# A change to a kernel

A Trainium2 kernel in Tile for eight cores. Each change is traced through the code before it is run; then its result is given, and at the end why.

## The inputs

From the reference program:

~~~python
D_MODEL = 1024
BATCH = 1
SEQ = 256
DEPTH = 2
HEAD_DIM = 64
D_MIX = D_MODEL
DN_HEADS = 6
DN_WIDTH = DN_HEADS * HEAD_DIM
FX_HEADS = 6
FX_WIDTH = FX_HEADS * HEAD_DIM
POOL_GROUPS = 4
POOL_WIDTH = D_MIX - DN_WIDTH - FX_WIDTH
POOL_GROUP_DIM = POOL_WIDTH // POOL_GROUPS
POOL_WINDOWS = (2, 4, 8, 16)
CONV_WIDTH = 4
DN_CHUNK = 64
FX_BLOCK = 128
D_FF = 2816
N_EXPERTS = 8
TOP_K = 2
D_FF_EXPERT = 1536
N_DENSE = (DEPTH + 1) // 2
N_MOE = DEPTH // 2
EPS = 1e-6
N_IN = 4 * DN_WIDTH + 2 * DN_HEADS + 3 * FX_WIDTH + FX_HEADS + POOL_WIDTH
kernel_name = 'hybrid_deltanet_fox_pool_moe'
F32 = jnp.float32
_drawn_inputs = setup_float32
def setup_float32(seed: int = 0) -> dict:
    key = jax.random.key(0)
    ks = list(jax.random.split(key, 32))
    counter = [0]
    def nk():
        counter[0] += 1
        return ks[counter[0] - 1]
    def nrm(shape, scale):
        return scale * jax.random.normal(nk(), shape, F32)
    def gain(shape):
        return 1.0 + nrm(shape, 0.05)
    L = DEPTH
    x = nrm((BATCH, SEQ, D_MODEL), 1.0)
    norm1 = gain((L, D_MODEL))
    w_in = nrm((L, D_MODEL, N_IN), D_MODEL ** -0.5)
    dn_conv = nrm((L, CONV_WIDTH, 3 * DN_WIDTH), CONV_WIDTH ** -0.5)
    dn_a_log = jnp.log(jax.random.uniform(nk(), (L, DN_HEADS), F32, 1.0, 16.0))
    dt0 = jnp.exp(jax.random.uniform(nk(), (L, DN_HEADS), F32, math.log(1e-3), math.log(1e-1)))
    dn_dt_bias = dt0 + jnp.log(-jnp.expm1(-dt0))
    dn_onorm = gain((L, HEAD_DIM))
    fx_qnorm = gain((L, HEAD_DIM))
    fx_knorm = gain((L, HEAD_DIM))
    fx_f_bias = 2.0 + nrm((L, FX_HEADS), 0.5)
    pool_w = nrm((L, POOL_GROUPS, POOL_GROUP_DIM, POOL_GROUP_DIM), POOL_GROUP_DIM ** -0.5)
    pool_scale = 1.0 + nrm((L, POOL_WIDTH), 0.1)
    w_out = nrm((L, D_MIX, D_MODEL), 0.5 * D_MIX ** -0.5)
    norm2 = gain((L, D_MODEL))
    ffn_gate = nrm((N_DENSE, D_MODEL, D_FF), D_MODEL ** -0.5)
    ffn_up = nrm((N_DENSE, D_MODEL, D_FF), D_MODEL ** -0.5)
    ffn_down = nrm((N_DENSE, D_FF, D_MODEL), 0.5 * D_FF ** -0.5)
    router = nrm((N_MOE, D_MODEL, N_EXPERTS), D_MODEL ** -0.5)
    moe_gate = nrm((N_MOE, N_EXPERTS, D_MODEL, D_FF_EXPERT), D_MODEL ** -0.5)
    moe_up = nrm((N_MOE, N_EXPERTS, D_MODEL, D_FF_EXPERT), D_MODEL ** -0.5)
    moe_down = nrm((N_MOE, N_EXPERTS, D_FF_EXPERT, D_MODEL), 0.5 * D_FF_EXPERT ** -0.5)
    return {'x': x, 'norm1': norm1, 'w_in': w_in, 'dn_conv': dn_conv, 'dn_a_log': dn_a_log,
            'dn_dt_bias': dn_dt_bias, 'dn_onorm': dn_onorm, 'fx_qnorm': fx_qnorm, 'fx_knorm': fx_knorm,
            'fx_f_bias': fx_f_bias, 'pool_w': pool_w, 'pool_scale': pool_scale, 'w_out': w_out,
            'norm2': norm2, 'ffn_gate': ffn_gate, 'ffn_up': ffn_up, 'ffn_down': ffn_down,
            'router': router, 'moe_gate': moe_gate, 'moe_up': moe_up, 'moe_down': moe_down}
def setup_float32(seed=0):
    import zlib
    import numpy as np
    out = dict(_drawn_inputs(seed))
    spreads = {}
    factors = {'fx_qnorm': 3.781, 'fx_knorm': 3.669}
    for name, (base, spread) in spreads.items():
        noise = np.random.default_rng([zlib.crc32(name.encode()), seed]).standard_normal(out[name].shape)
        drawn = base * np.exp(spread * noise) if base else spread * noise
        out[name] = __import__('jax').numpy.asarray(drawn.astype(out[name].dtype))
    for name, factor in factors.items():
        out[name] = (out[name] * factor).astype(out[name].dtype)
    return out
def setup_inputs():
    return {k: jnp.asarray(v).astype(jnp.bfloat16) for k, v in setup_float32(0).items()}
~~~

## The kernel

This version passes the check below. Parts that the changes do not touch are left out, as marked.

~~~python
import contextlib
import concourse.bass as bass
from concourse import mybir
F32 = mybir.dt.float32
BF = mybir.dt.bfloat16
I32 = mybir.dt.int32
AF = mybir.ActivationFunctionType
OP = mybir.AluOpType
AX = mybir.AxisListType
ET = mybir.EngineType
GROUPS = [list(range(8))]
AX8 = ("core_a", "core_b", "hbm")
EPS = 1e-6
NEG = -1.0e30
CLAMP = 40.0
LNEXP = "natural_log_exp_and_others"
def input_shard_spec():
    return {
        "w_out": (None, None, AX8),
        "ffn_gate": (None, None, AX8),
        "ffn_up": (None, None, AX8),
        "ffn_down": (None, AX8, None),
        "router": (None, AX8, None),
        "moe_gate": (None, AX8, None, None),
        "moe_up": (None, AX8, None, None),
        "moe_down": (None, AX8, None, None),
    }
def kernel(tc, ins, outs):
    nc = tc.nc
    with (
        tc.sbuf_pool(name="const", bufs=1) as cp,
        tc.sbuf_pool(name="work", bufs=1) as wp,
        tc.psum_pool(name="psum", bufs=2) as pp,
        nc.allow_low_precision("bf16 operands with fp32 accumulation"),
    ):
        with tc.manual_schedule(engines={ET.PE, ET.Activation, ET.DVE, ET.Pool}):
            _body(tc, nc, ins, outs[0], cp, wp, pp)
def _body(tc, nc, ins, out, cp, wp, pp):
    V, A, G, PE, SP = nc.vector, nc.scalar, nc.gpsimd, nc.tensor, nc.sync
    mm = PE.matmul
    def ct(shape, dt, name):
        return cp.tile(shape, dt, name=name)
    def wt(shape, dt, name, bufs=1):
        return wp.tile(shape, dt, name=name, tag=name, bufs=bufs)
    def ps(tag, shape, dt=F32):
        return pp.tile(shape, dt, name="ps_" + tag, tag=tag, bufs=1 if tag in ("c0", "c1") else 2)
    def rng(v, lo, hi):
        return nc.s_assert_within(v, lo, hi, skip_runtime_bounds_check_because="function of the core index in range(8)")
    def off(eng):
        pid = eng.partition_id()
        is6 = rng(eng.snap((pid * 43) >> 8), 0, 1)
        is7 = rng(eng.snap((pid + 1) >> 3), 0, 1)
        h = rng(eng.snap(pid - is6 - is7), 0, 5)
        return pid, is6, is7, h
    def spin(n, rhs=None, tag="pj"):
        w = 512 if rhs is None else 256
        p = ps(tag, [128, 512])
        for i in range(n):
            mm(p[:, 0:w], lhsT=warm[:, 0:128], rhs=warm[:] if rhs is None else rhs,
               start=True, stop=True)
# ... lines 61 to 66 left out
    xtok = cp.tile([128, 2, 1024], BF, name="xtok", tag="ag", bufs=3)
# ... lines 68 to 71 left out
    for l in range(2):
        W3.append(cp.tile([128, 8, 3, 128], BF, name=f"W3_{l}", tag=f"W3_{l}"))
# ... lines 74 to 76 left out
    def load_wab(l, e):
        e.dma_start(out=wab[:, l, :, 0:12], in_=wv[l][:, :, 1536:1548])
        e.dma_start(out=wab[:, l, :, 12:18], in_=wv[l][:, :, 2700:2706])
# ... lines 80 to 83 left out
    def load_pb3():
      for j, nm in enumerate(("dn_dt_bias", "dn_a_log", "fx_f_bias")):
        SP.dma_start(out=pb3[64:70, j, :], in_=ins[nm].rearrange("l h -> (l h)").unsqueeze(0).to_broadcast([6, 12]))
    pid, is6, is7, h = off(SP)
    def load_w3(l, b):
        if b == 0:
            o1 = h * 64 + is6 * (2706 - 320) + is7 * 128
            o2 = h * 64 + 1548 + is6 * (2770 - 1868) + is7 * 128
        else:
            o1 = h * 64 + 384 * b
            o2 = h * 64 + 1548 + 384 * b
        SP.dma_start(out=W3[l][:, :, b, 0:64], in_=wv[l][:, :, bass.ds(rng(SP.snap(o1), 0, 2898), 64)])
        SP.dma_start(out=W3[l][:, :, b, 64:128], in_=wv[l][:, :, bass.ds(rng(SP.snap(o2), 0, 2898), 64)])
    def load_w4(l):
        SP.dma_start(out=W4[l][:, :, 0:64], in_=wv[l][:, :, bass.ds(h * 64 + 1152, 64)])
# ... lines 99 to 104 left out
    G.memset(stag[:], 0.0)
    G.memset(stag[0:4, 0:64], 1.0)
    SP.dma_start(out=stag[0:2, 64:128], in_=ins["fx_qnorm"][:, :])
    SP.dma_start(out=stag[2:4, 64:128], in_=ins["fx_knorm"][:, :])
    SP.dma_start(out=stag[4:6, 0:64], in_=ins["dn_onorm"][:, :])
    SP.dma_start(out=stag[6:8, :], in_=ins["pool_scale"][:, bass.ds(is7 * 128, 128)])
    SP.dma_start(out=stag[8:10, :], in_=ins["norm1"][:, bass.ds(pid * 128, 128)])
    SP.dma_start(out=stag[10:12, :], in_=ins["norm2"][:, bass.ds(pid * 128, 128)])
    pw0 = ct([128, 2, 64], BF, "pw0")
    SP.dma_start(out=pw0[:], in_=ins["pool_w"][:, bass.ds(is7 * 2, 2)].rearrange("l g c d -> (g c) l d"))
    Wrb = ct([128, 8], BF, "Wrb")
    SP.dma_start(out=Wrb[:], in_=ins["router"][0])
    Wo = ct([128, 2, 8, 128], BF, "Wo")
    def load_wo(l):
        wo = ins["w_out"][l]
        SP.dma_start(out=Wo[0:64, l, 0:6, :], in_=wo[0:384, :].rearrange("(k p) c -> p k c", p=64))
        SP.dma_start(out=Wo[64:128, l, 0:6, :], in_=wo[384:768, :].rearrange("(k p) c -> p k c", p=64))
        SP.dma_start(out=Wo[:, l, 6:8, :], in_=wo[768:1024, :].rearrange("(k p) c -> p k c", p=128))
    load_wo(0)
    Wg = ct([128, 8, 352], BF, "Wg")
    Wu = ct([128, 8, 352], BF, "Wu")
    Wd = ct([128, 3, 1024], BF, "Wd")
    SP.dma_start(out=Wg[:], in_=ins["ffn_gate"][0].rearrange("(k p) c -> p k c", p=128))
    SP.dma_start(out=Wu[:], in_=ins["ffn_up"][0].rearrange("(k p) c -> p k c", p=128))
    SP.dma_start(out=Wd[:, 0:2, :], in_=ins["ffn_down"][0, 0:256, :].rearrange("(k p) c -> p k c", p=128))
    SP.dma_start(out=Wd[0:96, 2, :], in_=ins["ffn_down"][0, 256:352, :])
    load_wab(1, SP)
    load_w4(1)
    for b in (1, 0, 2):
        load_w3(1, b)
    load_wo(1)
    Mg = ct([128, 8, 1536], BF, "Mg")
    Mu = ct([128, 8, 1536], BF, "Mu")
    Md = ct([128, 12, 1024], BF, "Md")
    mg = ins["moe_gate"][0, 0].rearrange("(k p) c -> p k c", p=128)
    mu = ins["moe_up"][0, 0].rearrange("(k p) c -> p k c", p=128)
    md = ins["moe_down"][0, 0].rearrange("(k p) c -> p k c", p=128)
    def load_moe(k):
        SP.dma_start(out=Mg[:, k:k + 2, :], in_=mg[:, k:k + 2, :])
        SP.dma_start(out=Mu[:, k:k + 2, :], in_=mu[:, k:k + 2, :])
    SP.dma_start(out=Mg[:, 0:2, :], in_=mg[:, 0:2, :])
    def load_moe_mid():
        V.memset(Mg[0:1, 2:6:2, 0:1], 0.0)
        V.memset(Mu[0:1, 2:6:2, 0:1], 0.0)
        load_moe(2)
        load_moe(4)
    def load_moe_rest():
        V.memset(Mg[0:1, 6, 0:1], 0.0)
        V.memset(Mu[0:1, 0:8:6, 0:1], 0.0)
        V.memset(Md[0:1, 0:12:4, 0:1], 0.0)
        SP.dma_start(out=Mu[:, 0:2, :], in_=mu[:, 0:2, :])
        load_moe(6)
        for k in range(0, 12, 4):
            SP.dma_start(out=Md[:, k:k + 4, :], in_=md[:, k:k + 4, :])
    spin(5)
    io_i = ct([128, 128], F32, "io_i")
    G.iota(io_i[:], pattern=[[1, 128]], base=0, channel_multiplier=0, allow_small_or_imprecise_dtypes=True)
    io_p = ct([128, 1], I32, "io_p")
    G.iota(io_p[:], pattern=[[0, 1]], base=0, channel_multiplier=1)
    epst = ct([128, 1], F32, "epst")
    G.memset(epst[:], EPS)
    R = slice(64, 70)
    clampt = ct([128, 1], F32, "clampt")
    G.memset(clampt[:], CLAMP)
    e6 = ct([70, 6], F32, "e6")
    G.memset(e6[R, :], 1.0)
    G.affine_select(out=e6[R, :], in_=e6[R, :], pattern=[[-1, 6]], compare_op=OP.is_equal,
                    fill=0.0, base=0, channel_multiplier=1)
    keep = ct([70, 256], BF, "keep")
    G.memset(keep[R, :], 1.0)
    TLF = ct([128, 128], F32, "TLF")
    xrow = ct([128, 3, 256], F32, "xrow")
    bcol = ct([128, 1], F32, "bcol")
    G.memset(bcol[:], 0.0)
    for t in (TLF,):
        G.memset(t[:], 0.0)
        G.memset(t[R, :], 1.0)
    onesr = ct([128, 128], F32, "onesr")
    G.memset(onesr[:], 1.0 / (16 * 1024))
    onesh = ct([128, 128], BF, "onesh")
    G.memset(onesh[:], 1.0 / (16 * 1024))
    tab = ct([128, 4, 8], F32, "tab")
    G.memset(tab[:], 0.0)
    G.memset(tab[:, 0, 0:6], 1.0)
    G.memset(tab[64:128, 1, :], 1.0)
    G.memset(tab[:, 1, 7:8], 1.0)
    G.memset(tab[:, 2, 7:8], 1.0)
    G.memset(tab[64:128, 3, 7:8], 1.0)
    bd = ct([128, 128], BF, "bd")
    G.memset(bd[:], 0.0)
    G.memset(bd[0:64, 0:64], 1.0)
    G.memset(bd[64:128, 64:128], 1.0 / 64)
    bd2 = ct([64, 64], BF, "bd2")
    G.memset(bd2[:], 1.0 / 64)
    G.memset(xrow[:], 0.0)
    ones16 = ct([128, 16], BF, "ones16")
    G.memset(ones16[:], 1.0)
    io_pf = ct([128, 1], F32, "io_pf")
    V.tensor_copy(io_pf[:], io_p[:])
    ident = ct([128, 128], BF, "ident")
    V.tensor_scalar(ident[:], io_i[:], io_pf[:], None, OP.is_equal)
    identf = ct([128, 128], F32, "identf")
    V.tensor_scalar(identf[:], io_i[:], io_pf[:], None, OP.is_equal)
    jb = ct([128, 8], I32, "jb")
    jf = ct([128, 8], F32, "jf")
    for i, sh in enumerate((1, 4)):
        V.tensor_scalar(jb[:, i:i + 1], io_p[:], sh, None, OP.arith_shift_right)
    V.tensor_copy(jf[:, 0:2], jb[:, 0:2])
    def rsqrt(o, i, scale=1.0, post=-0.5):
        A.activation(o, i, AF.Ln, bias=epst[0:o.shape[0], :], scale=scale)
        A.activation(o, o, AF.Exp, scale=post)
    xT0 = cp.tile([128, 8, 256], BF, name="xT0", tag="ag", bufs=3)
    lmask = ct([128, 3, 128], BF, "lmask")
    for i, b in enumerate((2, 16)):
        vi = wt([128, 128], F32, "vi", 2)
        G.iota(vi[:], pattern=[[1, 128 // b], [0, b]], base=0, channel_multiplier=0,
               allow_small_or_imprecise_dtypes=True)
        G.tensor_scalar(lmask[:, 2 - 2 * i, :], vi[:], jf[:, i:i + 1], None, OP.is_equal)
    gT = ct([128, 8], F32, "gT")
    pg0 = ps("pj", [128, 8], BF)
    PE.transpose(pg0[:], stg0[:], ident[0:8, 0:8])
    V.tensor_copy(gT[:], pg0[:])
    junk = cp.tile([128, 8, 128], BF, name="junk", tag="agh", bufs=4)
    ss0 = ct([128, 2], F32, "ss0")
    for b in range(2):
        A.activation(junk[:].rearrange("p a b -> p (a b)"), xtok[:, b, :], AF.Square, accum_out=ss0[:, b:b + 1])
    rsqrt(ss0[:], ss0[:], 1.0 / 1024)
    stgA = ct([24, 64], BF, "stgA")
    for q, tag in enumerate(("c0", "c1", "fx", "pj")):
        if q == 2:
            V.tensor_copy(stgA[:], stga[:, bass.ds(hv * 64, 64)])
        px = ps(tag, [128, 2, 256], BF)
        for b in range(2):
            for k in range(2):
                PE.transpose(px[:, k, 128 * b:128 * b + 128],
                             xtok[:, b, (2 * q + k) * 128:(2 * q + k + 1) * 128], ident[:])
        for k in range(2):
            kk = 2 * q + k
            if kk not in (5, 7):
                V.tensor_scalar(xT0[:, kk, :], px[:, k, :], gT[:, kk:kk + 1], None, OP.mult)
            else:
                A.activation(xT0[:, kk, :], px[:, k, :], AF.Copy, scale=gT[:, kk:kk + 1])
    def w4_cols(l):
        for j, (c0, s0) in enumerate(((hv, 0), (hv + 6, 1), (hv + 12, 2))):
            V.tensor_copy(W4[l][:, :, 64 + s0:70:3], wab[:, l, :, bass.ds(c0, 1)].to_broadcast([128, 8, 2]))
    cdiag = ct([64, 24, 64], BF, "cdiag")
    sA_ = ct([64, 24], F32, "sA_")
    def conv_cols():
        p = ps("sx", [64, 24], BF)
        PE.transpose(p[:], stgA[:], ident[0:24, 0:24])
        return p
    def conv_diags(l):
        for b in (1, 0, 2):
            conv_diag(l, b)
    def conv_diag(l, b):
        r = b * 8 + l * 4
        t = l * 12 + b
        G.tensor_tensor(cdiag[:, r:r + 4, :], ident[0:64, 0:64].unsqueeze(1).to_broadcast([64, 4, 64]),
                        sA_[:, t:t + 10:3].unsqueeze(2).to_broadcast([64, 4, 64]), OP.mult)
    pcc = conv_cols()
    spin(2)
    dg = wt([128, 2, 128], F32, "dg")
    for b in range(2):
        V.tensor_scalar(dg[:, b, :], identf[:], ss0[:, b:b + 1], 16.0 * 1024, OP.mult, OP.mult)
    V.tensor_copy(sA_[:], pcc[:])
    conv_diag(0, 1)
    w4_cols(0)
    def ecol(i):
        return e6[R, i:i + 1]
    rc_ = ct([70, 16], F32, "rc_")
    def rcol(i):
        return rc_[R, i:i + 1]
    V.tensor_tensor(rcol(0), ecol(0), ecol(3), OP.add)
    V.tensor_tensor(rcol(1), ecol(1), ecol(4), OP.add)
    V.tensor_scalar(rcol(2), rcol(0), 2.0, -1.0, OP.mult, OP.add)
    V.tensor_scalar(rcol(3), rcol(1), -1.0, 1.0, OP.mult, OP.add)
    V.scalar_tensor_tensor(rcol(10), ecol(2), -1.0, ecol(5), OP.mult, OP.subtract)
    V.tensor_scalar(rcol(8), ecol(0), -1.0, None, OP.mult)
    V.tensor_copy(rcol(9), ecol(3))
    V.tensor_tensor(rcol(15), ecol(3), ecol(4), OP.add)
    V.tensor_copy(bcol[R, :], ecol(4))
    fb = ct([70, 1], F32, "fb")
    V.tensor_tensor(fb[R, :], ecol(5), ecol(4), OP.subtract)
    mP = ct([128, 128], BF, "mP")
    mF = ct([128, 128], BF, "mF")
    sel = ct([128, 4], F32, "sel")
    hsel = sel[:, 0:1]
    psel = ct([128, 1], F32, "psel")
    nhsel = ct([128, 1], F32, "nhsel")
    def scan_consts():
        V.tensor_scalar(mP[:], io_i[:], io_pf[:], NEG, OP.is_lt, OP.mult)
        V.tensor_scalar(keep[R, :], keep[R, :], rcol(3), None, OP.mult)
    def sel_consts():
        V.tensor_copy(sel[:], tab[:, :, bass.ds(pidv, 1)].rearrange("p a o -> p (a o)"))
    def attn_consts():
        V.tensor_scalar(psel[:], hsel, -1.0, 1.0, OP.mult, OP.add)
        V.tensor_scalar(nhsel[:], hsel, -0.5, None, OP.mult)
        V.tensor_scalar(mF[:], io_i[:], io_pf[:], NEG, OP.is_gt, OP.mult)
    def more_consts():
        V.tensor_scalar(TLF[R, :], TLF[R, :], ecol(5), None, OP.mult)
    pr0 = ps("fx", [128, 256])
    for b in range(2):
        mm(pr0[:, 128 * b:128 * b + 128], lhsT=onesr[:], rhs=dg[:, b, :], start=True, stop=True)
    r0 = wt([128, 256], F32, "r")
    A.copy(r0[:], pr0[:])
    def first_r():
        return r0
    win = ct([128, 1], F32, "win")
    ic16 = ct([128, 16], F32, "ic16")
    icnt = ct([128, 256], F32, "icnt")
    pt6 = ct([70, 6], F32, "pt6")
    ea = ct([70, 2], F32, "ea")
    def head_params():
        V.tensor_copy(pt6[R, :], pb3[R, :, :].rearrange("p j (l h) -> p (j l) h", l=2)[:, :, bass.ds(hv, 1)].rearrange("p a o -> p (a o)"))
        V.tensor_scalar(rc_[R, 4:6], pt6[R, 0:2], rcol(0), None, OP.mult)
        V.scalar_tensor_tensor(rc_[R, 4:6], pt6[R, 4:6], rcol(10), rc_[R, 4:6], OP.mult, OP.add)
        A.activation(ea[R, :], pt6[R, 2:4], AF.Exp)
    def window():
        V.tensor_scalar(win[:], sel[:, 1:2], 2.0, 2.0, OP.mult, OP.add)
        V.scalar_tensor_tensor(win[:], sel[:, 2:3], 4.0, win[:], OP.mult, OP.add)
        V.scalar_tensor_tensor(win[:], sel[:, 3:4], 8.0, win[:], OP.mult, OP.add)
    def counts():
        V.tensor_scalar(ic16[:], io_i[:, 0:16], 1.0, win[:], OP.add, OP.min)
        V.reciprocal(ic16[:], ic16[:])
    def rscales(l):
        G.tensor_scalar(rcol(11 + l), ea[R, l:l + 1], ecol(0), -1.0, OP.mult, OP.mult)
        G.tensor_scalar(rcol(6 + l), ea[R, l:l + 1], ecol(3), -1.0, OP.mult, OP.mult)
        G.tensor_tensor(rcol(6 + l), rcol(6 + l), fb[R, :], OP.add)
    def masks():
        G.tensor_tensor(lmask[:, 1, :], lmask[:, 0, :], lmask[:, 2, :], OP.subtract)
        same16 = wt([128, 128], BF, "same16")
        G.tensor_copy(same16[:], lmask[:, 0, :])
        G.tensor_tensor(lmask[:, 0, :], ident[:], lmask[:, 2, :], OP.subtract)
        G.tensor_scalar(lmask[:, 2, :], same16[:], -1.0, 1.0, OP.mult, OP.add)
    sT = ct([128, 12], F32, "sT")
    pls_ = ct([128, 2], F32, "pls_")
    onq = ct([64, 2], F32, "onq")
    res0 = ct([128, 256], F32, "res0")
    pw = ct([128, 2, 128], BF, "pw")
    def pool_consts():
        G.tensor_copy(icnt[:], ic16[:, 15:16].to_broadcast([128, 256]))
        G.tensor_copy(icnt[:, 0:16], ic16[:])
    def late_params():
        p = ps("sx", [128, 12], BF)
        PE.transpose(p[:], stag[0:12, :], ident[0:12, 0:12])
        A.copy(sT[:], p[:])
        G.tensor_scalar(sT[:, 0:2], sT[:, 0:2], 0.125, None, OP.mult)
        G.tensor_scalar(onq[:], sT[0:64, 4:6], hsel[0:64, :], None, OP.mult)
        G.tensor_scalar(pls_[:], sT[:, 6:8], psel[:], None, OP.mult)
    def residual():
        pidp = PE.partition_id()
        pr = ps("c0", [128, 256])
        for b in range(2):
            mm(pr[:, b * 128:(b + 1) * 128], lhsT=xtok[:, b, bass.ds(pidp * 128, 128)], rhs=ident[:],
               start=True, stop=True)
        A.copy(res0[:], pr[:])
    io1 = ct([128, 128], F32, "io1")
    tri = ct([128, 128], BF, "tri")
    onesb = ct([128, 128], BF, "onesb")
    Wr = ct([128, 8], F32, "Wr")
    def moe_consts():
        G.tensor_scalar(io1[:], io_i[:], 1.0, None, OP.add)
        G.tensor_scalar(tri[:], io_i[:], io_pf[:], None, OP.is_ge)
        G.memset(onesb[:], 1.0)
        G.tensor_copy(Wr[:], Wrb[:])
    def exchange(sends, name):
        with multi([d for d, *_ in sends]) as send:
            for d, src, kind, pat in sends:
                send(d, src, kind, pat)
    @contextlib.contextmanager
    def multi(dsts):
        with tc.collective(replica_groups=GROUPS, shared_outs=[d[:] for d in dsts], sems=len(dsts)) as cc:
            sems, pend = list(cc.sems), []
            def send(d, src, kind, pat):
                sem = sems.pop(0)
                inc = cc.remote_dma_broadcast_einops(d[:], src, remote_sem=sem, **{kind: pat})
                pend.append((sem, inc, d))
            def wait():
                for sem, inc, d in pend:
                    cc.wait_inc(sem, inc, acquire=[d[:]])
                pend.clear()
            send.wait = wait
            yield send
            wait()
    def agtile(name):
        return cp.tile([128, 8, 256], BF, name=name, tag="ag", bufs=3)
    def allgather(src, name):
        dst = agtile(name)
        exchange([(dst, src, "repeat", "R p f -> S p R f")], name)
        return dst
    def share_x(res, gcol, name):
        xs = wt([128, 256], BF, "xs")
        V.tensor_scalar(xs[:], res[:], gcol, None, OP.mult)
        sq = wt([128, 256], BF, "sqs")
        A.activation(sq[:], res[:], AF.Square)
        p = ps("fx", [16, 256])
        mm(p[:], lhsT=ones16[:], rhs=sq[:], start=True, stop=True)
        ssr = wt([16, 256], BF, "ssr")
        V.tensor_copy(ssr[:], p[:])
        spin(3)
        spin(8, xs[:])
        dst = agtile(name)
        ssa = wt([128, 256], BF, "ssa")
        exchange([(dst, xs[:], "repeat", "R p f -> S p R f"),
                  (ssa, ssr[:], "repeat", "R p f -> S (R p) f")], name)
        return dst, ssa
    def row_rms(ssa):
        p = ps("fx", [128, 256])
        mm(p[:], lhsT=onesh[:], rhs=ssa[:], start=True, stop=True)
        r = wt([128, 256], F32, "r")
        rsqrt(r[:], p[:])
        return r
    D = slice(0, 64)
    H = slice(64, 128)
    JB = ((0, 256, 0), (256, 128, 128))
    def mixer(l, xT, rfun):
        pad = wt([128, 3, 260], BF, "pad")
        G.memset(pad[:, :, 0:4], 0.0)
        t4 = wt([70, 256], F32, "t4")
        rx = wt([70, 256], F32, "rx")
        ra = wt([70, 256], F32, "ra")
        sz = wt([64, 256], F32, "sz")
        gz = wt([64, 256], F32, "gz")
        qk = wt([128, 2, 256], BF, "qk")
        vT = wt([128, 256], BF, "vT")
        val = wt([70, 256], F32, "val")
        XR, XL, XLb = (xrow[:, i, :] for i in range(3))
        pj = {}
        def proj(b, tag):
            pj[b] = ps(tag, [128, 256])
            for k in range(8):
                mm(pj[b][:], lhsT=W3[l][:, k, b, :], rhs=xT[:, k, :], start=(k == 0), stop=(k == 7))
        def scaled(b):
            V.tensor_tensor(pad[:, b, 4:260], pj[b][:], r[:], OP.mult)
        pc = {}
        sk = wt([64, 256], F32, "sk")
        sv = wt([64, 256], F32, "sv")
        sq = wt([64, 256], F32, "sq")
        def conv(b, tag):
            pc[b] = ps(tag, [64, 256])
            for tau in range(4):
                mm(pc[b][:], lhsT=cdiag[:, b * 8 + l * 4 + tau, :], rhs=pad[D, b, 1 + tau:257 + tau],
                   start=(tau == 0), stop=(tau == 3))
        def sig(t, i, src=None):
            A.activation(t, t if src is None else src, AF.Ln if i == 1 else AF.Exp, **(
                dict(bias=1.0) if i == 1 else dict(scale=-1.0)))
        def clamped(t, b):
            V.tensor_scalar(t, pc[b][:], -CLAMP, None, OP.max)
        pj[1] = ps("pj", [128, 256])
        for k in range(8):
            if l and k == 4:
                r = rfun()
            mm(pj[1][:], lhsT=W3[l][:, k, 1, :], rhs=xT[:, k, :], start=(k == 0), stop=(k == 7))
        if l == 0:
            r = rfun()
        if l == 0:
            head_params()
        scaled(1)
        G.tensor_copy(qk[H, 1, :], pad[H, 1, 4:260])
        if l == 0:
            conv_diag(0, 0)
            rscales(0)
            conv_diag(0, 2)
            scan_consts()
        p4 = ps("pj", [70, 256])
        for k in range(8):
            mm(p4[:], lhsT=W4[l][:, k, :], rhs=xT[:, k, :], start=(k == 0), stop=(k == 7))
        V.tensor_tensor(t4[:], p4[:], r[0:70, :], OP.mult)
        ra_ops = [(lambda: A.activation(ra[R, :], t4[R, :], AF.Abs, scale=rcol(2), bias=rcol(4 + l))),
                  (lambda: A.activation(ra[R, :], ra[R, :], AF.Exp, scale=-1.0)),
                  (lambda: A.activation(ra[R, :], ra[R, :], AF.Ln, bias=1.0))]
        conv(1, "fx")
        if l == 0:
            sel_consts()
        clamped(sk[:], 1)
        V.tensor_scalar(rx[R, :], t4[R, :], rcol(2), rcol(4 + l), OP.mult, OP.add)
        for i, f in enumerate(ra_ops):
            f()
            sig(sk[:], i)
        if l:
            load_moe_rest()
        proj(0, "c0")
        if l == 0:
            masks()
            attn_consts()
        scaled(0)
        proj(2, "c1")
        conv(0, "sx")
        if l == 0:
            late_params()
        sqk = wt([128, 2, 256], BF, "sqk")
        rn = wt([128, 2, 256], F32, "rn")
        qn = wt([128, 2, 256], BF, "qn")
        A.activation(sq[:], pc[0][:], AF.Relu, bias=clampt[D, :])
        spin(2, tag="c0")
        V.scalar_tensor_tensor(rx[R, :], rx[R, :], 0.0, ra[R, :], OP.max, OP.add)
        V.tensor_tensor(qk[D, 1, :], sk[:], pc[1][:], OP.mult)
        V.tensor_tensor(sqk[:, 1, :], qk[:, 1, :], qk[:, 1, :], OP.mult)
        pn1 = ps("pj", [128, 256])
        mm(pn1[:], lhsT=bd[:], rhs=sqk[:, 1, :], start=True, stop=True)
        rsqrt(rn[:, 1, :], pn1[:])
        V.tensor_tensor_scan(val[R, :], keep[R, :], rx[R, :], 0.0, OP.mult, OP.add)
        G.tensor_copy(qk[H, 0, :], pad[H, 0, 4:260])
        G.tensor_scalar(sz[:], t4[D, :], -CLAMP, None, OP.max)
        V.tensor_scalar(XR[R, :], val[R, :], rcol(6 + l), rcol(8), OP.mult, OP.add)
        V.tensor_scalar(XLb[R, :], val[R, :], rcol(11 + l), rcol(15), OP.mult, OP.add)
        V.scalar_tensor_tensor(qn[:, 1, :], qk[:, 1, :], sT[:, 2 + l:3 + l], rn[:, 1, :], OP.mult, OP.mult)
        scaled(2)
        V.tensor_scalar(XL[R, :], val[R, :], rcol(11 + l), rcol(9), OP.mult, OP.add)
        if l == 0:
            more_consts()
            window()
            counts()
        Z = 16
        xp = wt([128, Z + 256], F32, "xp")
        G.memset(xp[:, 0:Z], 0.0)
        G.tensor_copy(xp[:, Z:], pad[:, 0, 4:260])
        sA = wt([128, Z + 256], F32, "sA")
        tA = wt([128, Z + 256], F32, "tA")
        G.memset(sA[:, 0:1], 0.0)
        G.tensor_tensor(sA[:, 1:], xp[:, 1:], xp[:, 0:Z + 255], OP.add)
        for w, c in ((2, 1), (4, 2), (8, 3)):
            G.tensor_tensor(tA[:, w:], sA[:, 0:Z + 256 - w], sel[:, c:c + 1].to_broadcast([128, Z + 256 - w]), OP.mult)
            G.tensor_tensor(sA[:, w:], sA[:, w:], tA[:, w:], OP.add)
            if w == 2:
                G.tensor_copy(vT[H], pad[H, 2, 4:260])
        if l == 0:
            pool_consts()
            rscales(1)
        G.tensor_tensor(sA[:, Z:], sA[:, Z:], icnt[:], OP.mult)
        yp = wt([128, 256], BF, "yp")
        G.tensor_tensor(yp[:], sA[:, Z:], xp[:, Z:], OP.subtract)
        def expo_mat(x_, lhs, js=(0, 1)):
            for j in js:
                c0, n, i0 = JB[j]
                mm(x_[:, c0:c0 + n], lhsT=lhs[:, 128 * j:128 * j + 128], rhs=XR[:, i0:i0 + n], start=True, stop=False)
                mm(x_[:, c0:c0 + 128], lhsT=ident[:], rhs=mP[:], start=False, stop=True)
        EA = wt([128, 512], BF, "EA")
        EP = wt([128, 384], BF, "EP")
        XA = ps("c0", [128, 512])
        for _ in range(4):
            mm(XA[:], lhsT=warm[:, 0:128], rhs=warm[:], start=True, stop=True)
        expo_mat(XA, XLb)
        conv(2, "fx")
        A.activation(EA[:, 0:384], XA[:, 0:384], AF.Exp)
        XP = ps("fx", [128, 512])
        KK = ps("pj", [128, 512])
        for j, (c0, n, i0) in enumerate(JB):
            mm(KK[:, c0:c0 + n], lhsT=qn[D, 1, 128 * j:128 * j + 128], rhs=qn[D, 1, i0:i0 + n], start=True, stop=True)
        A.activation(sq[:], sq[:], AF.Exp, scale=-1.0, bias=clampt[D, :])
        sig(sq[:], 1)
        A.activation(sv[:], pc[2][:], AF.Relu, bias=clampt[D, :])
        sig(sz[:], 0)
        sig(sq[:], 2)
        A.activation(sv[:], sv[:], AF.Exp, scale=-1.0, bias=clampt[D, :])
        def diag(t):
            return t.rearrange("p (a b) -> p a b", a=2)[:, :, 0:128]
        def lm(i):
            return lmask[:, i, :].unsqueeze(1).to_broadcast([128, 2, 128])
        Sl = wt([128, 3, 2, 128], BF, "Sl")
        EA0 = wt([128, 2, 128], BF, "EA0")
        V.tensor_tensor(EA0[:], diag(EA[:]), lm(0), OP.mult)
        V.tensor_tensor(Sl[:, 0], diag(KK[:]), EA0[:], OP.mult)
        S = wt([128, 2, 256], BF, "S")
        Sf = S[:].rearrange("p a b -> p (a b)")
        V.scalar_tensor_tensor(Sf[:, 0:384], KK[:, 0:384], -1.0, EA[:, 0:384], OP.mult, OP.mult)
        def masked(i):
            V.tensor_tensor(Sl[:, i], S[:, :, 0:128], lm(i), OP.mult)
        if l == 0:
            G.memset(pw[:], 0.0)
            for j in range(2):
                G.tensor_copy(pw[64 * j:64 * j + 64, :, 64 * j:64 * j + 64], pw0[64 * j:64 * j + 64])
        PT = wt([128, 2, 256], BF, "PT")
        Vf = wt([128, 2, 64], BF, "Vf")
        Rv = wt([128, 2, 64], BF, "Rv")
        beta = wt([128, 2], F32, "beta")
        pe = wt([128, 2, 256], BF, "pe")
        nmx = wt([128, 2], F32, "nmx")
        rs = wt([128, 2], F32, "rs")
        rd = wt([128, 2, 128], BF, "rd")
        FT = wt([128, 3, 128], BF, "FT")
        plm = wt([128, 256], F32, "plm")
        snd = wt([128, 256], BF, "snd")
        L10 = wt([128, 128], BF, "L10")
        sc = [None, None]
        st = {}
        def scores(qb, early):
            n = 128 * (qb + 1)
            if early:
                sc[qb] = ps("sx", [128, 256])
                mm(sc[qb][:, 0:n], lhsT=TLF[:], rhs=XR[:, 0:n], start=True, stop=False)
                mm(sc[qb][:, n - 128:n], lhsT=ident[:], rhs=mF[:], start=False, stop=False)
            else:
                mm(sc[qb][:, 0:n], lhsT=qn[H, 0, 128 * qb:128 * qb + 128], rhs=qn[H, 1, 0:n], start=False, stop=True)
        def rowmax(qb):
            n = 128 * (qb + 1)
            V.tensor_reduce(nmx[:, qb:qb + 1], sc[qb][:, 0:n], AX.X, OP.max, negate=True)
        def expo(qb):
            n = 128 * (qb + 1)
            A.activation(pe[:, qb, 0:n], sc[qb][:, 0:n], AF.Exp, bias=nmx[:, qb:qb + 1], accum_out=rs[:, qb:qb + 1])
        def norm(qb):
            V.reciprocal(rs[:, qb:qb + 1], rs[:, qb:qb + 1])
            V.tensor_scalar(rd[:, qb, :], ident[:], rs[:, qb:qb + 1], None, OP.mult)
        def after_0():
            V.tensor_tensor(qk[D, 0, :], sq[:], pc[0][:], OP.mult)
            V.tensor_tensor(sqk[:, 0, :], qk[:, 0, :], qk[:, 0, :], OP.mult)
            sig(sv[:], 1)
            sig(sz[:], 1)
            sig(sz[:], 2)
            G.tensor_tensor(gz[:], sz[:], t4[D, :], OP.mult)
            expo_mat(XP, XL, (0,))
            pb = ps("pj", [128, 2])
            for j in range(2):
                mm(pb[:, j:j + 1], lhsT=XR[:, 128 * j:128 * j + 128], rhs=bcol[:], start=True, stop=True)
            st["pb"] = pb
        def after_a1():
            pn0 = ps("pj", [128, 256])
            mm(pn0[:], lhsT=bd[:], rhs=sqk[:, 0, :], start=True, stop=True)
            sig(sv[:], 2)
            A.activation(beta[:], st["pb"][:], AF.Exp)
            A.activation(rn[:, 0, :], pn0[:], AF.Ln, bias=epst[:])
            masked(2)
        def after_b1():
            V.tensor_tensor(vT[D], sv[:], pc[2][:], OP.mult)
            expo_mat(XP, XL, (1,))
            A.activation(rn[:, 0, :], rn[:, 0, :], AF.Exp, scale=-0.5)
            p = ps("pj", [128, 128], BF)
            PE.transpose(p[:], S[:, 0, 128:256], ident[:])
            V.tensor_copy(L10[:], p[:])
        def after_c1():
            V.scalar_tensor_tensor(qn[:, 0, :], qk[:, 0, :], sT[:, l:l + 1], rn[:, 0, :], OP.mult, OP.mult)
            A.activation(EP[:], XP[:, 0:384], AF.Exp)
            ptv = ps("pj", [128, 2, 128], BF)
            for j in range(2):
                PE.transpose(ptv[:, j, :], vT[:, 128 * j:128 * j + 128], ident[:])
            st["ptv"] = ptv
            scores(0, True)
        def after_d1():
            scores(1, False)
            for j in range(2):
                V.tensor_scalar(Rv[:, j, :], st["ptv"][:, j, 0:64], beta[:, j:j + 1], None, OP.mult)
            A.copy(Vf[:], st["ptv"][:, :, 64:128])
        def after_a2():
            scores(0, False)
            QK = ps("pj", [128, 512])
            for j, (c0, n, i0) in enumerate(JB):
                mm(QK[:, c0:c0 + n], lhsT=qn[D, 1, 128 * j:128 * j + 128], rhs=qn[D, 0, i0:i0 + n],
                   start=True, stop=True)
            rowmax(1)
            V.tensor_tensor(PT[:, 1, 0:128], QK[:, 256:384], EP[:, 256:384], OP.mult)
            st["QK"] = QK
        def after_b2():
            expo(1)
            rowmax(0)
            V.tensor_tensor(PT[:, 0, :], st["QK"][:, 0:256], EP[:, 0:256], OP.mult)
            st["py"] = ps("pj", [128, 256])
            mm(st["py"][:], lhsT=pw[:, l, :], rhs=yp[:], start=True, stop=True)
        def after_c2():
            expo(0)
            norm(1)
        def after_d2():
            A.activation(plm[:], st["py"][:], AF.Copy, scale=pls_[:, l:l + 1])
        def stage(n, build, name, bufs=1):
            out_ = []
            for d in range(2):
                p = ps(f"c{d}", [128, n, 128])
                build(p, d)
                t = wt([128, n, 128], BF, f"{name}{d}", bufs)
                (V.tensor_copy if d == 0 else A.copy)(t[:], p[:])
                out_.append(t)
            for _ in range(2):
                mm(XP[:, 384:512], lhsT=warm[:, 0:128], rhs=warm[:, 0:128], start=True, stop=True)
            return out_
        def acc(o, *terms):
            for i, (a_, b_) in enumerate(terms):
                mm(o, lhsT=a_, rhs=b_, start=(i == 0), stop=(i == len(terms) - 1))
        I_ = ident[:]
        masked(1)
        scores(1, True)
        def b0(p, d):
            acc(p[:, 1, :], (I_, I_), (Sl[:, 0, d, :], I_))
            acc(p[:, 0, :], (I_, I_), (I_, Sl[:, 0, d, :]))
        T = stage(2, b0, "xy", 2)
        after_0()
        for g, hooks in ((1, (after_a1, after_b1, after_c1, after_d1)), (2, (after_a2, after_b2, after_c2, after_d2))):
            def ba(p, d):
                acc(p[:, 0, :], (Sl[:, g, d, :], T[d][:, 1, :]))
                acc(p[:, 1, :], (T[d][:, 1, :], Sl[:, g, d, :]))
            E1 = stage(2, ba, "e")
            hooks[0]()
            def bb(p, d):
                e, et = E1[d][:, 0, :], E1[d][:, 1, :]
                acc(p[:, 0, :], (et, e))
                acc(p[:, 1, :], (e, et))
                acc(p[:, 2, :], (I_, T[d][:, 0, :]), (e, T[d][:, 0, :]))
            E2 = stage(3, bb, "f")
            hooks[1]()
            def bc(p, d):
                e, et, ft = (E2[d][:, i, :] for i in range(3))
                acc(p[:, 0, :], (et, e))
                acc(p[:, 1, :], (I_, ft), (e, ft))
            E4 = stage(2, bc, "g")
            hooks[2]()
            def bd_(p, d):
                e, gt = E4[d][:, 0, :], E4[d][:, 1, :]
                acc(p[:, 0, :], (I_, gt), (e, gt))
                if g == 1:
                    acc(p[:, 1, :], (gt, I_), (gt, e))
            T = stage(2 if g == 1 else 1, bd_, "xy" if g == 1 else "xz", 2 if g == 1 else 1)
            hooks[3]()
        def fox0():
            ppt = ps("fx", [128, 3, 128])
            for i, (qb, k0) in enumerate(((0, 0), (1, 0), (1, 128))):
                mm(ppt[:, i, :], lhsT=pe[:, qb, k0:k0 + 128], rhs=rd[:, qb, :], start=True, stop=True)
            V.tensor_copy(FT[:], ppt[:])
        def fox():
            pf = ps("fx", [128, 256])
            mm(pf[H, :], lhsT=Vf[:, 0, :], rhs=FT[:, 0:2, :].rearrange("p a b -> p (a b)"), start=True, stop=False)
            mm(pf[H, 128:256], lhsT=Vf[:, 1, :], rhs=FT[:, 2, :], start=False, stop=True)
            st["pf"] = pf
        U = wt([128, 2, 64], BF, "U")
# ... lines 726 to 731 left out
        WT = wt([128, 128], BF, "WT")
# ... lines 733 to 756 left out
        for b in range(2):
            V.scalar_tensor_tensor(og[:, th[b]], pos_[b][:], onq[:, l:l + 1], gz[:, th[b]], OP.mult, OP.mult)
            V.tensor_tensor(og[:, th[b]], og[:, th[b]], plm[D, th[b]], OP.add)
        V.scalar_tensor_tensor(snd[H], st["pf"][H], hsel[H], plm[H], OP.mult, OP.add)
        for b in range(2):
            V.tensor_tensor(snd[D, th[b]], og[:, th[b]], rno[:, th[b]], OP.mult)
# ... lines 763 to 765 left out
    def wout(l, o, res, name):
        p = ps("c0", [128, 256])
        for k in range(8):
            mm(p[:], lhsT=Wo[:, l, k, :], rhs=o[:, k, :], start=(k == 0), stop=(k == 7))
        nres = ct([128, 256], F32, name)
        V.tensor_tensor(nres[:], p[:], res[:], OP.add)
        return nres
    snd = mixer(0, xT0, first_r)
# ... lines 774 to 782 left out
    for j, n in enumerate((128, 128, 96)):
        pg = ps("pj", [128, 256])
        pu = ps("sx", [128, 256])
        for k in range(8):
            mm(pg[0:n], lhsT=Wg[:, k, c0:c0 + n], rhs=xT[:, k, :], start=(k == 0), stop=(k == 7))
# ... lines 788 to 804 left out
    parts = [cp.tile([128, 8, 128], BF, name=f"part{t}", tag="agh", bufs=4) for t in range(2)]
    rcs = [cp.tile([128, 8, 128], BF, name=f"rc0{t}", tag="agh", bufs=4) for t in range(2)]
    pds = {}
    pieces = {(0, 0): (0, 4, "c1"), (0, 1): (4, 2, "fx"), (0, 2): (6, 2, "c0"),
              (1, 0): (0, 4, "pj"), (1, 1): (4, 2, "sx"), (1, 2): (6, 2, "fx")}
    def down(t, i, js):
        c0, n_, tag = pieces[t, i]
        if js[0] == 0:
            pds[t, i] = ps(tag, [128, n_, 128])
        for j in js:
            n = (128, 128, 96)[j]
            for c in range(n_):
                mm(pds[t, i][:, c, :], lhsT=Wd[0:n, j, 128 * (c0 + c):128 * (c0 + c) + 128],
                   rhs=hid[0:n, j, 128 * t:128 * t + 128], start=(j == 0 and c == 0), stop=(j == 2 and c == n_ - 1))
    def emit(t, i):
        c0, n_, _ = pieces[t, i]
        (V.tensor_copy if i == 1 else A.copy)(parts[t][:, c0:c0 + n_, :], pds[t, i][:])
# ... lines 822 to 835 left out
    for t in range(2):
        p = ps(("c0", "c1")[t], [128, 128])
        for k in range(8):
            mm(p[:], lhsT=ident[:], rhs=rcs[t][:, k, :], start=(k == 0), stop=(k == 7))
        V.tensor_tensor(res2[:, 128 * t:128 * t + 128], p[:], res1[:, 128 * t:128 * t + 128], OP.add)
    xT, ssa = share_x(res2, sT[:, 9:10], "xg2")
    snd = mixer(1, xT, lambda: row_rms(ssa))
    o = allgather(snd[:], "o1")
    res3 = wout(1, o, res2, "res3")
    CAP = 96
# ... lines 846 to 860 left out
    x6 = cp.tile([128, 8, 2, 128], BF, name="x6", tag="ag", bufs=3)
# ... lines 862 to 870 left out
    lgt = ct([128, 2, 9], F32, "lgt")
    V.tensor_reduce(lgt[:].rearrange("p a b -> p (a b)"), l6[:].rearrange("p r f -> p f r"), AX.X, OP.add)
    rcl = ct([128, 2], F32, "rcl")
    A.activation(rcl[:].unsqueeze(2), lgt[:, :, 8:9], AF.Ln, bias=epst[:], scale=16.0)
# ... lines 875 to 880 left out
    V.tensor_tensor(inb[:].unsqueeze(2), mine, m8[:, :, 1:2], OP.is_ge)
    pcs = ps("fx", [128, 2])
    mm(pcs[:, 0:1], lhsT=tri[:], rhs=inb[:, 0:1], start=True, stop=True)
    mm(pcs[:, 1:2], lhsT=tri[:], rhs=inb[:, 1:2], start=True, stop=False)
# ... lines 885 to 895 left out
    late = cp.tile([128, 8, 3, 128], BF, name="late", tag="W3_0")
# ... lines 897 to 899 left out
    def crowd():
        pc8 = ps("fx", [128, 8])
        for b in range(2):
            mm(pc8[:], lhsT=onesb[:], rhs=in8[:, b, :], start=(b == 0), stop=(b == 1))
        V.tensor_reduce(cntf[:], pc8[0:1, :], AX.X, OP.max)
        V.tensor_copy(cnt[:], cntf[:])
    def gates():
        V.tensor_tensor(d3[:, :, 0:1], mine, m8[:, :, 0:1], OP.subtract)
        V.tensor_tensor(d3[:, :, 1:2], m8[:, :, 1:2], m8[:, :, 0:1], OP.subtract)
        for b in range(2):
            A.activation(d3[:, b, :], d3[:, b, :], AF.Exp, scale=rcl[:, b:b + 1])
        V.tensor_scalar(den[:], d3[:, :, 1:2], 1.0, None, OP.add)
        V.reciprocal(den[:], den[:])
        V.tensor_tensor(gate[:].unsqueeze(2), d3[:, :, 0:1], den[:], OP.mult)
        V.tensor_tensor(gate[:], gate[:], inb[:], OP.mult)
    pga = cp.tile([CAP, 8, 2, 128], BF, name="pga", tag="ag", bufs=3)
    rcs = [cp.tile([CAP, 8, 64], BF, name=f"rc1{h}", tag="agh", bufs=4) for h in range(2)]
    fin = ct([128, 2, 128], BF, "fin")
    fo_t = cp.tile([128, 8, 3, 128], BF, name="fo_t", tag="W3_1")
    fo_f = fo_t[:].rearrange("p a b c -> p (a b c)")
    fos = [fo_f[:, 1024 * b:1024 * b + 1024].rearrange("p (k c) -> p k c", k=8) for b in range(2)]
    def expert(base, send):
        po_ = pos
        if base:
            po_ = wt([128, 2], F32, "posb")
            V.tensor_scalar(po_[:], pos[:], -float(base), None, OP.add)
        Pm = wt([128, 2, CAP], BF, "Pm")
        for b in range(2):
            V.tensor_scalar(Pm[:, b, :], io1[:, 0:CAP], po_[:, b:b + 1], mr[:, b:b + 1], OP.is_equal, OP.mult)
        xgs = wt([128, 8, CAP], BF, "xgs")
        for q in range(2):
            p = ps(("pj", "sx")[q], [128, 4, CAP])
            for k in range(4):
                for b in range(2):
# ... lines 934 to 946 left out
        for j in range(0, 12, 2):
            pg = ps("pj", [128, 2, CAP])
            pu = ps("sx", [128, 2, CAP])
            for w_, p in ((Mg, pg), (Mu, pu)):
                for i in range(2):
# ... lines 952 to 957 left out
            if j == 4:
                ppg = ps("fx", [CAP, 2, 128], BF)
                for b in range(2):
                    PE.transpose(ppg[:, b, :], Pg[:, b, :], ident[:])
# ... lines 962 to 968 left out
        yv = ym[0:CAP, :].rearrange("p (h s f) -> p h s f", h=2, s=8)
        for h, s0, n, tag in ((0, 0, 8, "c1"), (1, 0, 4, "fx"), (1, 4, 4, "c0")):
            p = ps(tag, [CAP, n, 64])
            for j in range(12):
# ... lines 973 to 978 left out
        send.wait()
        po = {(b, h): ps(("pj", "sx")[b], [128, 64]) for b in range(2) for h in range(2)}
        for b, h in po:
            if not base:
# ... lines 983 to 990 left out
    def store():
        for b in range(2):
            SP.dma_start(out=out[0, 128 * b:128 * b + 128, :], in_=fos[b][:].rearrange("p k c -> p (k c)"))
# ... lines 994 to 1000 left out
    with tc.If(over[0] > CAP):
        for base in (CAP, 2 * CAP):
            with multi([pga] + rcs) as send:
                po = expert(base, send)
                for b, h in po:
                    f = fin[:, b, 64 * h:64 * h + 64]
                    V.tensor_tensor(f, po[b, h][:], f, OP.add)
        with multi(fos) as send:
            for b in range(2):
# ... lines 1010 to 1012 left out
~~~

## The check

Each version is built for the chip and then run in the instruction-level simulator with its race detector on. The run must end, and the outputs must be finite and agree with the reference within bounds. A version can fail by a data race, a semaphore race, a deadlock, NaN or inf, wrong values, a read of memory that it has not written, or a refusal by the build. The simulator fills memory that was never written with NaN and refuses most reads of bytes that still belong to an earlier tile. Tile gives a tile its slot at its first write; tiles of one tag take their slots in the order in which the code first writes them, while other ready work may be reordered; a deadlock over slots is found when the kernel is built. The race detector takes semaphore waits and drains, with what follows from them, as order. Queue order serves between TensorE's matmuls and transposes, except in the row-tile case below; on another engine it does not order a compute instruction's write after an earlier compute instruction's read, whatever the distance. It also counts as data races, when nothing orders them, two engines on one PSUM bank and 32-partition quadrant, reads included; two matmuls from different row tiles of one tiling mode into one bank and quadrant; and two Pool instructions in which different Q7 cores both read or both write the same 16 partitions, the cores being counted from each operand's start partition. A wait on an engine's compute instruction covers its earlier compute instructions. Most reads of SBUF or PSUM bytes last written under another tensor's name are refused, padding included.

## Change 1, to the kernel above

~~~diff
--- before.py
+++ after.py
@@ -183,13 +183,17 @@
     G.memset(onesr[:], 1.0 / (16 * 1024))
     onesh = ct([128, 128], BF, "onesh")
     G.memset(onesh[:], 1.0 / (16 * 1024))
-    tab = ct([128, 4, 8], F32, "tab")
+    tab = ct([128, 5, 8], F32, "tab")
     G.memset(tab[:], 0.0)
     G.memset(tab[:, 0, 0:6], 1.0)
     G.memset(tab[64:128, 1, :], 1.0)
     G.memset(tab[:, 1, 7:8], 1.0)
     G.memset(tab[:, 2, 7:8], 1.0)
     G.memset(tab[64:128, 3, 7:8], 1.0)
+    G.memset(tab[0:64, 4, 0:7], 2.0)
+    G.memset(tab[64:128, 4, 0:7], 4.0)
+    G.memset(tab[0:64, 4, 7:8], 8.0)
+    G.memset(tab[64:128, 4, 7:8], 16.0)
     bd = ct([128, 128], BF, "bd")
     G.memset(bd[:], 0.0)
     G.memset(bd[0:64, 0:64], 1.0)
@@ -287,7 +291,7 @@
     V.tensor_tensor(fb[R, :], ecol(5), ecol(4), OP.subtract)
     mP = ct([128, 128], BF, "mP")
     mF = ct([128, 128], BF, "mF")
-    sel = ct([128, 4], F32, "sel")
+    sel = ct([128, 5], F32, "sel")
     hsel = sel[:, 0:1]
     psel = ct([128, 1], F32, "psel")
     nhsel = ct([128, 1], F32, "nhsel")
@@ -309,7 +313,7 @@
     A.copy(r0[:], pr0[:])
     def first_r():
         return r0
-    win = ct([128, 1], F32, "win")
+    win = sel[:, 4:5]
     ic16 = ct([128, 16], F32, "ic16")
     icnt = ct([128, 256], F32, "icnt")
     pt6 = ct([70, 6], F32, "pt6")
@@ -319,12 +323,8 @@
         V.tensor_scalar(rc_[R, 4:6], pt6[R, 0:2], rcol(0), None, OP.mult)
         V.scalar_tensor_tensor(rc_[R, 4:6], pt6[R, 4:6], rcol(10), rc_[R, 4:6], OP.mult, OP.add)
         A.activation(ea[R, :], pt6[R, 2:4], AF.Exp)
-    def window():
-        V.tensor_scalar(win[:], sel[:, 1:2], 2.0, 2.0, OP.mult, OP.add)
-        V.scalar_tensor_tensor(win[:], sel[:, 2:3], 4.0, win[:], OP.mult, OP.add)
-        V.scalar_tensor_tensor(win[:], sel[:, 3:4], 8.0, win[:], OP.mult, OP.add)
     def counts():
-        V.tensor_scalar(ic16[:], io_i[:, 0:16], 1.0, win[:], OP.add, OP.min)
+        V.tensor_scalar(ic16[:], io_i[:, 0:16], 1.0, win, OP.add, OP.min)
         V.reciprocal(ic16[:], ic16[:])
     def rscales(l):
         G.tensor_scalar(rcol(11 + l), ea[R, l:l + 1], ecol(0), -1.0, OP.mult, OP.mult)
@@ -488,6 +488,8 @@
             masks()
             attn_consts()
         scaled(0)
+        if l == 0:
+            more_consts()
         proj(2, "c1")
         conv(0, "sx")
         if l == 0:
@@ -511,10 +513,6 @@
         V.scalar_tensor_tensor(qn[:, 1, :], qk[:, 1, :], sT[:, 2 + l:3 + l], rn[:, 1, :], OP.mult, OP.mult)
         scaled(2)
         V.tensor_scalar(XL[R, :], val[R, :], rcol(11 + l), rcol(9), OP.mult, OP.add)
-        if l == 0:
-            more_consts()
-            window()
-            counts()
         Z = 16
         xp = wt([128, Z + 256], F32, "xp")
         G.memset(xp[:, 0:Z], 0.0)
@@ -542,15 +540,15 @@
         EA = wt([128, 512], BF, "EA")
         EP = wt([128, 384], BF, "EP")
         XA = ps("c0", [128, 512])
-        for _ in range(4):
+        for _ in range(3):
             mm(XA[:], lhsT=warm[:, 0:128], rhs=warm[:], start=True, stop=True)
         expo_mat(XA, XLb)
-        conv(2, "fx")
         A.activation(EA[:, 0:384], XA[:, 0:384], AF.Exp)
         XP = ps("fx", [128, 512])
         KK = ps("pj", [128, 512])
         for j, (c0, n, i0) in enumerate(JB):
             mm(KK[:, c0:c0 + n], lhsT=qn[D, 1, 128 * j:128 * j + 128], rhs=qn[D, 1, i0:i0 + n], start=True, stop=True)
+        conv(2, "sx")
         A.activation(sq[:], sq[:], AF.Exp, scale=-1.0, bias=clampt[D, :])
         sig(sq[:], 1)
         A.activation(sv[:], pc[2][:], AF.Relu, bias=clampt[D, :])
@@ -568,6 +566,8 @@
         S = wt([128, 2, 256], BF, "S")
         Sf = S[:].rearrange("p a b -> p (a b)")
         V.scalar_tensor_tensor(Sf[:, 0:384], KK[:, 0:384], -1.0, EA[:, 0:384], OP.mult, OP.mult)
+        if l == 0:
+            counts()
         def masked(i):
             V.tensor_tensor(Sl[:, i], S[:, :, 0:128], lm(i), OP.mult)
         if l == 0:
~~~

### Trace

1. The diff, hunk by hunk.
   - `tab` and `sel` grow from 4 to 5 columns. Four `G.memset` lines fill `tab[:, 4, :]`.
   - `win` becomes the view `sel[:, 4:5]`. `window()` is removed, and `counts()` reads `win`.
   - `more_consts()` (writes `TLF`) moves up to just after `scaled(0)`.
   - The block `more_consts(); window(); counts()` before `Z = 16` is removed.
   - The warm matmuls into `XA` (tag c0) drop from 4 to 3.
   - `conv(2, "fx")` becomes `conv(2, "sx")` and moves behind the KK matmuls.
   - `counts()` (writes `ic16`) is called after the `Sf` operation, for l == 0.

2. Are the new window values right?
   - The old formula was 2 + 2·sel1 + 4·sel2 + 8·sel3.
   - Cores 0 to 6: `tab[64:128, 1, :]` is 1 and columns 2 and 3 are 0, giving 2 on the lower half and 4 on the upper.
   - Core 7: sel1 = 1 and sel2 = 1 on all rows and sel3 = 1 on the upper half, giving 8 and 16.
   - The new memsets write 2, 4, 8 and 16 in the same places, so the values agree.
   - They begin at partitions 0 and 64 and follow `G.memset(tab[:], 0.0)`. Each Q7 core owns 16 partitions of both, so no two cores touch the same rows.

3. Does `sel_consts()` still fit? `tab[:, :, bass.ds(pidv, 1)]` is [128, 5, 1], rearranged to [128, 5], and `sel` is [128, 5]. The shapes match. Other readers use columns 0 to 3, which are unchanged. `win` as a scalar is a [128, 1] fp32 SBUF operand, legal on VectorE. `sel_consts()` runs after `conv(1, "fx")`, well before `counts()`.

4. `more_consts()` early: it reads `TLF`, already set to 1 on rows 64 to 69, and `ecol(5)`, set at the start. The move brings the write further ahead of that read and closes.

5. Three warm matmuls instead of four: each has `start=True`, and `expo_mat(XA, XLb)` opens with `start=True` on each column range. JB gives columns 0 to 255 and 256 to 383, so the 384 columns read are all rewritten. The count has no effect on values.

6. Who writes `ic16` before it is read?
   - The writers are the two lines of `counts()`: `V.tensor_scalar(ic16[:], io_i[:, 0:16], 1.0, win, ...)` and the reciprocal.
   - The readers are in `pool_consts()`: `G.tensor_copy(icnt[:], ic16[:, 15:16].to_broadcast([128, 256]))` and `G.tensor_copy(icnt[:, 0:16], ic16[:])`.
   - Order in `mixer(0, ...)` after the change: `Z = 16`, the `xp` and `sA` work, the loop over w = 2, 4, 8, then `if l == 0: pool_consts()`, then `icnt` multiplies `sA`, then `yp`. After that come `XA`, KK, `conv(2, "sx")`, `S` and `Sf`, and only then `counts()`.
   - In the old code `counts()` stood before `Z = 16`, so both reads had a writer in front of them. That writer is gone from there.

7. Can Tile mend that order? Its dependencies follow the order in which instructions are traced. The Pool copies are traced before any write of `ic16`, so no read-after-write edge exists. The later Vector write becomes a write after read instead. It must follow the Pool copies, so no schedule can put the value in place first.

8. Could an earlier call fill `ic16`? The only other mixer call is for l = 1, which comes later and skips `counts()`. `ic16` is its own tile in the const pool, with no write before the mixer in the printed lines, and the lines omitted around lines 61 to 104 precede its definition. The read therefore meets bytes never written under that name, and Tile has not yet given the tile a slot by a write.

9. Does `conv(2, "sx")` have a slot?
   - Tag sx has 2 buffers. For l = 0 the sequence is `pcc`, `pc[0]`, the `late_params` tile, `pc[2]`, then `sc[1]` from `scores(1, True)`.
   - `pc[0]` is still read in `after_0` by `V.tensor_tensor(qk[D, 0, :], sq[:], pc[0][:], OP.mult)`.
   - The `late_params` tile is free after `A.copy(sT[:], p[:])`, so `pc[2]` gets its slot. `pc[2]` lives until `after_b1`.
   - `scores(1, True)` is then a third live tile and must wait for `after_0`'s Vector read.

10. Does that wait close a cycle? `manual_schedule` names PE and DVE. If these keep the code's order, the TensorE queue stands at `scores(1, True)` with the `b0` matmuls behind it. Vector must pass `V.tensor_copy(t[:], p[:])` of stage `b0` before `after_0`, and that copy needs those matmuls. This is a deadlock over slots if the order is kept. If ready work may pass, the `b0` matmuls on c0 and c1 could go first and the cycle would break.

11. Tag fx after the change: `pc[1]`, whose last read is `qk[D, 1, :]`, then `XP`, later `ppt` and `pf`. Dropping `pc[2]` from fx only relieves it. KK on pj follows `pn1`, read by `rsqrt(rn[:, 1, :], pn1[:])` earlier. The WAR on `sv` and the bank separation are Tile's tile-level waits.

12. Weighing. The read of `ic16` in `pool_consts()` has no writer before it on any schedule, and it stands earlier in the code than `scores(1, True)`. The sx deadlock is a second fault; it depends on the order that `manual_schedule` keeps, and would come first only if the build lets the unwritten read through to the simulator. The forecast is a failure by a read of memory that was never written, with the slot deadlock as the main alternative.

Verdict before the run: it reads memory that it has not written, or goes out of bounds (chance of passing: 2 in 100).

### Result

The version deadlocked.

~~~text
concourse.bass_interp.DeadlockException: Deadlock detected!
Tile ps_sx_527 (needed by I-528, InstMatmult from kernel.py::595) is waiting for a slot of tag 'sx' of pool 'psum' (bufs=2); all of that tag's slots are held by ps_sx_422, ps_sx_492.
If the tiles on a line above must be live at the same time, raise bufs= for their tag or give some of them another tag.
Core 0, ins I-529, InstMatmult from kernel.py::596 deadlocked waiting for instruction I-528, InstMatmult from kernel.py::595 to start in instruction I-529
Core 0, ins I-531, InstMatmult from kernel.py::680 deadlocked waiting for instruction I-529, InstMatmult from kernel.py::596 to start in instruction I-531
Core 0, ins I-532, InstMatmult from kernel.py::680 deadlocked waiting for instruction I-531, InstMatmult from kernel.py::680 to start in instruction I-532
Core 0, ins I-533, InstMatmult from kernel.py::680 deadlocked waiting for instruction I-532, InstMatmult from kernel.py::680 to start in instruction I-533
Core 0, ins I-536, InstTensorCopy from kernel.py::673 deadlocked waiting for instruction I-532, InstMatmult from kernel.py::680 to complete in instruction I-536
Core 0, ins I-536, InstTensorCopy from kernel.py::673 deadlocked waiting for instruction I-534, InstMatmult from kernel.py::680 to complete in instruction I-536
Core 0, ins I-539, InstMatmult from kernel.py::680 deadlocked waiting for instruction I-538, InstMatmult from concourse/kernel
~~~

## Trying a fix

Steps 9 and 10 found it: `ps_sx_527` is `sc[1]`, holders `ps_sx_422` and `ps_sx_492` are `pc[0]` and `pc[2]`. Lines 595/596, 680 and 673 are `scores`, `acc` and the stage copy. The moved convolution needs tag fx; step 6's unwritten `ic16` needs earlier `counts()`.

~~~diff
--- before.py
+++ after.py
@@ -491,4 +491,5 @@
         if l == 0:
             more_consts()
+            counts()
         proj(2, "c1")
         conv(0, "sx")
@@ -549,5 +550,5 @@
         for j, (c0, n, i0) in enumerate(JB):
             mm(KK[:, c0:c0 + n], lhsT=qn[D, 1, 128 * j:128 * j + 128], rhs=qn[D, 1, i0:i0 + n], start=True, stop=True)
-        conv(2, "sx")
+        conv(2, "fx")
         A.activation(sq[:], sq[:], AF.Exp, scale=-1.0, bias=clampt[D, :])
         sig(sq[:], 1)
@@ -567,6 +568,4 @@
         Sf = S[:].rearrange("p a b -> p (a b)")
         V.scalar_tensor_tensor(Sf[:, 0:384], KK[:, 0:384], -1.0, EA[:, 0:384], OP.mult, OP.mult)
-        if l == 0:
-            counts()
         def masked(i):
             V.tensor_tensor(Sl[:, i], S[:, :, 0:128], lm(i), OP.mult)
~~~

The first write of `XP` comes in stage `b0`, after the moved convolution, so fx keeps its old order `pc[1]`, `pc[2]`, `XP`, and `XP` needs only `pc[1]` released. On sx, `sc[1]` again takes the `late_params` slot. `counts()` now follows `sel_consts()` and precedes `pool_consts()`, which closes the hidden unwritten read. The new Pool memsets of `tab` resemble earlier ones that pass; an unseen fault in left-out lines is the remaining risk. Chance of passing: 92 in 100.

The patched version passed the check.

The run confirms that the two mends together pass; neither was tested alone, and nothing was run on a chip. The patch cures the fault. It keeps the convolution behind the KK matmuls, the `tab` column and three warm matmuls, but gives up `counts()` after `Sf`. The code also allows `pool_consts()` and the Pool lines that use `icnt` to follow `counts()` there, ahead of the `yp` read in `after_b2`.

## Why change 1 failed

The deciding rule, from the message and the code: a tile first written on an in-order queue needs a slot whose last reader does not depend on later work of that queue. Before the change, `conv(2, "fx")` kept `pc[2]` off sx, so the `late_params` slot was free for `sc[1]`. The second fault's rule is that Tile's edges follow the order of the code, so a read placed before its first write gets no writer.

On a chip. The build stops while the instructions are being ordered, so no program exists and nothing reaches a chip.

The trace in hindsight. Steps 9 and 10 found the cycle but left it conditional, and step 12 ranked it second, saying it "would come first only if the build lets the unwritten read through to the simulator". The printed check says that a slot deadlock is found at build, while the simulator's NaN filling acts later. Step 10's condition was the right one: the deadlock shows that the code's order was kept on TensorE and Vector.

The second fault, `ic16` read by `pool_consts()` before `counts()` writes it, stands in the printed order, but the build stopped before the simulator could meet it. How it would have been reported is not run. The patched version lacks it, since `counts()` now stands before `pool_consts()`.

Step 2 is false where it says "no two cores touch the same rows". Cores count from the operand's start, so `tab[64:128, 4, 0:7]` has core 0 on partitions 64 to 79, where `tab[:]` has core 4. The bytes overlap, so Tile's tracking of write after write, not separate rows, must order them; the patched version keeps these memsets and passes.

To carry over. When a PSUM tile moves to another tag, list that tag's live tiles at each later first write, and check that the freeing read does not wait on matmuls queued behind that write. When two faults are found, rank a slot cycle found at build ahead of a fault that only the simulator meets.
